# A change to a kernel

A Trainium2 kernel in raw Bass. Each change is traced through the code before it is run; then its result is given, and at the end why.

## The inputs

From the reference program:

~~~python
D_MODEL = 1024
BATCH = 1
SEQ = 512
DEPTH = 2
N_A = DEPTH // 2
N_B = DEPTH - N_A
H_A = 4
DK_A = D_MODEL // H_A
DV_A = 2 * DK_A
WIDTH_A = H_A * DV_A
CHUNK = 128
ROPE_BASE_A = 10000.0
H_B = 16
QK_NOPE = 128
QK_ROPE = 64
V_HEAD = 128
Q_LORA = 768
KV_LORA = 512
WIDTH_B = H_B * V_HEAD
Q_BLOCK = 128
ROPE_BASE_B = 10000.0
IN_A = H_A * DK_A * 2 + WIDTH_A + WIDTH_A
IN_B = Q_LORA + WIDTH_B
DEEPNORM_ALPHA = (2.0 * DEPTH) ** 0.25
DEEPNORM_BETA = (8.0 * DEPTH) ** -0.25
DEPTH_2 = 1
MIX_WIDTH = D_MODEL
POOL_WIDTH = MIX_WIDTH // 2
POOL_WINDOWS = (2, 4, 8, 16)
N_POOL_GROUPS = len(POOL_WINDOWS)
POOL_GROUP = POOL_WIDTH // N_POOL_GROUPS
NA_WIDTH = MIX_WIDTH - POOL_WIDTH
NA_HEAD_DIM = 64
NA_HEADS = NA_WIDTH // NA_HEAD_DIM
GRID_W = 64
WIN_ROWS = 8
WIN_COLS = 16
COL_BLOCK = 16
COL_BAND = 2 * WIN_COLS
N_COL_BLOCKS = GRID_W // COL_BLOCK
D_FF = 4 * D_MODEL
IN_WIDTH = POOL_WIDTH + 3 * NA_WIDTH
EPS = 1e-6
_drawn_inputs = setup_inputs
def setup_inputs(seed=0):
    out = dict(first_inputs(seed))
    for name, value in second_inputs(seed + 1).items():
        if name != "x":
            out[name + "_2"] = value
    return out
def setup_inputs(seed=0):
    import zlib
    import numpy as np
    out = dict(_drawn_inputs(seed))
    spreads = {}
    factors = {'b_q_norm': 8.0,
     'kv_norm': 8.0,
     'norm_mix_g_2': 4.723,
     'norm_mlp_g_2': 3.364,
     'final_g_2': 2.868}
    for name, (base, spread) in spreads.items():
        noise = np.random.default_rng([zlib.crc32(name.encode()), seed]).standard_normal(out[name].shape)
        drawn = base * np.exp(spread * noise) if base else spread * noise
        out[name] = __import__('jax').numpy.asarray(drawn.astype(out[name].dtype))
    for name, factor in factors.items():
        out[name] = (out[name] * factor).astype(out[name].dtype)
    return out
~~~

## The kernel

This version passes the check below. Parts that the changes do not touch are left out, as marked.

~~~python
from collections import namedtuple
from contextlib import ExitStack
import numpy as np
import concourse.bass as bass
from concourse import mybir
F32 = mybir.dt.float32
F32R = mybir.dt.float32r
BF16 = mybir.dt.bfloat16
ALU = mybir.AluOpType
ACT = mybir.ActivationFunctionType
AX = mybir.AxisListType.X
P = 128
# ... lines 13 to 22 left out
HB, NOPE, ROPE, VH = 16, 128, 64, 128
QLORA, KVLORA = 768, 512
KQ, KC = QLORA // P, KVLORA // P
PAIRS = HB // 2
# ... lines 27 to 52 left out
L0 = M0 + 4 * PAIRS
WO = L0 + 8
UP = WO + 4
END = UP + 16
# ... lines 57 to 67 left out
BO = Seven(2, 14, 14, END + 8, 8, (33, 33, 33, 33), ((2, 3), (4, 5), (6, 7), (0, 1), (2, 3), (4, 5), (6, 7)))
UPN, UA = 16, 28
DN = Seven(4, UA + 2 * UPN, 28, END + 16, 16, (36, 36, 36, 40), ((0, 1), (2, 3), (4, 5), (6, 7), (0, 1), (2, 3), (4, 5)))
PANELS = DN.w + 16
# ... lines 72 to 108 left out
def program(nc, t, out):
    with ExitStack() as ctx:
# ... lines 111 to 188 left out
            kr = sb("kr", [P, 3, SEQ], F32R, h)
# ... lines 190 to 219 left out
            br_lo = sb("br_lo", [P, 2, PK, HALF], F32R, h)
# ... lines 221 to 281 left out
        bld = xt_ld[0:4]
# ... lines 283 to 357 left out
        m_s = sem("m_s")
# ... lines 359 to 407 left out
        d_shi = sem("d_shi")
        d_slo = sem("d_slo")
# ... lines 410 to 425 left out
        def source(st):
            return oT if st is AO else bT if st is BO else hid
# ... lines 428 to 439 left out
        def operand_parts(st, d):
            hi, lo = (ar_hi, ar_lo) if st is AO else (br_hi, br_lo) if st is BO else (dr_hi, dr_lo)
            return (hi[:, d % 3], lo[:, d % 3]) if d % 3 < 2 else (s_hi2[:, :, :], s_lo2[:, :, :])
        def own_panel(st):
            return B0 if st is AO else L0 if st is BO else END
# ... lines 445 to 450 left out
        def seven_stage(st, d):
            if st is DN:
# ... lines 453 to 455 left out
        def seven_parts(st, d):
            if st is DN:
# ... lines 458 to 489 left out
        def kept(st):
            return ax if st is AO else bx if st is BO else dx
# ... lines 492 to 539 left out
        def _(sp):
# ... lines 541 to 559 left out
                    sp.dma_start(cols[:, :], t["cols"]).then_inc(aux["const"], 16)
                    head_load(h, AK)
                    head_load(h, A_B21)
                else:
                    sp.wait_ge(g_plo, 10 * h)
                    sp.wait_ge(g_sum, 3 + 4 * h - 1)
                    head_load(h, AQ)
                    sp.wait_ge(g_dlo, 8 * h - 2)
                    head_load(h, AK)
                    sp.wait_ge(g_dlo, 8 * h)
                    head_load(h, A_B11)
                sp.wait_ge(g_plo, 10 * h + 2)
                head_load(h, A_B22)
                if h:
                    sp.wait_ge(a_on, 4 * h)
                    head_load(h, A_B21)
                sp.wait_ge(g_plo, 10 * h + 6)
                head_load(h, A_B12)
            def seven_load(st, d):
                f, g = divmod(d, st.dq)
                if d >= 3:
                    sp.wait_ge(d_tlo, 2 * (st.at + d - 2))
                if g == 0 and SUMMED[f] is not None:
                    sp.wait_ge(t_sum, 16 * st.ready[SUMMED[f]])
                sp.dma_start(seven_stage(st, d)[:, 0:PAN], seven_panel(st, f, g)).then_inc(d_ld[(st.at + d) % 3], 16)
            sp.wait_ge(g_plo, 10 * HA)
            sp.wait_ge(g_sum, 3 + 4 * HA - 1)
            seven_load(AO, 0)
            sp.wait_ge(g_dlo, 8 * HA - 2)
            seven_load(AO, 1)
            sp.wait_ge(a_m, 7 * HA)
            for d in range(2, 14):
                seven_load(AO, d)
            for p in range(B0, M0 - 1):
                if p < B0 + 2:
                    sp.wait_ge(d_tlo, 2 * (AO.at + 13 + p - B0))
                load(p)
            load(M0 - 1, PAN_R)
            def store(pair):
                for e in range(2):
                    sp.wait_ge(m_og, 2 * pair + (e + 3))
                    sp.dma_start(t["o_spill"][bass.ds(2 * pair + e, 1), :, :].rearrange("a p n -> (a p) n"),
                                 gt[:, e, :]).then_inc(m_st[e], 16)
            load(M0, PANEL)
            load(M0 + 1)
            load(M0 + 2, PAN, 0, 512)
            load(M0 + 3, 1024)
            sp.wait_ge(m_ws, USED + 4)
            load(M0 + 4, PANEL, free=False)
            load(M0 + 5)
            load(M0 + 6, PAN, 0, 512)
            with sp.Fori(0, PAIRS // 2 - 1) as i:
                for s in range(2):
                    store(2 * i + s)
                    load(M0 + 4 * s + 7, 1024, 8 * i)
                    sp.wait_ge(m_ws, 8 * i + (USED + 4 * s + 8))
                    load(M0 + 4 * s + 8, PANEL, 8 * i, free=False)
                    load(M0 + 4 * s + 9, PAN, 8 * i)
                    load(M0 + 4 * s + 10, PAN, 8 * i, 512)
            store(PAIRS - 2)
            load(L0 - 1, 1024)
            def heads(c4):
                for e in range(2):
                    sp.wait_ge(m_st[e], 32 * (c4 + 1) + 16)
                sp.dma_start(bT[:, 4 * c4:4 * c4 + 4, :], t["o_spill"][4 * c4:4 * c4 + 4, :, :].rearrange(
# ... lines 625 to 633 stand in the diff
            sp.wait_ge(m_g, 4 * PAIRS + 2)
            sp.dma_start(xres[:, 0:2, :], t["x_spill"][:, 0:2, :]).then_inc(aux["x"], 16)
            sp.wait_ge(m_g, 4 * PAIRS + 4)
            seven_load(BO, 2)
            seven_load(BO, 3)
            store(PAIRS - 1)
            heads(3)
            sp.wait_ge(m_gt, 3 * PAIRS + 3)
            sp.dma_start(xres[:, 2, :], t["x_spill"][:, 2, :]).then_inc(aux["x"], 16)
            for d in range(4, 14):
                seven_load(BO, d)
            for p in range(L0, L0 + 6):
                if p < L0 + 2:
                    sp.wait_ge(d_tlo, 2 * (BO.at + 13 + p - L0))
                load(p)
            def band(hp):
                b = hp % 2
                if hp >= 2:
                    sp.wait_ge(l_blo, hp - 1)
                grid = t["v_spill"].rearrange("(r c) n -> r c n", c=GRID)
                for j in range(NBLK):
                    for half in range(2):
                        sp.dma_start(nv[:, b, 2 * j + half, :],
                                     grid[4 * half:4 * half + 4, BAND_START[j]:BAND_START[j] + BAND,
                                          hp * P:(hp + 1) * P]).then_inc(vld[b], 16)
            sp.wait_ge(vst, 16)
            band(0)
            band(1)
            load(L0 + 6)
            load(L0 + 7)
            band(2)
            band(3)
            for p in range(WO, UP):
                load(p)
            def up_load(n):
                i = n // 2
                if n == 0:
                    sp.wait_ge(e_oc, 2 * NS)
                    sp.wait_ge(l_blo, HN // 2)
                elif n < 3:
                    sp.wait_ge(w_lo, 2 * (WO + 2 + n))
                else:
                    sp.wait_ge(d_tlo, 2 * (UA + n - 2))
                to = up_set(n)[0]
                c, c2 = slice(512 * (i % 4), 512 * (i % 4) + 512), slice(1024 * (i % 2), 1024 * (i % 2) + 1024)
                if n % 2 == 0:
                    sp.dma_start(to[:, 0:512], t["usum"][0, i // 4, :, c]).then_inc(d_ld[(UA + n) % 3], 16)
                    sp.dma_start(to[:, 512:1536], t["w"][UP + 8 + i // 2, :, c2]).then_inc(d_ld[(UA + n) % 3], 16)
                else:
                    sp.dma_start(to[:, 0:512], t["w"][UP + 4 + i // 4, :, c]).then_inc(d_ld[(UA + n) % 3], 16)
                    sp.dma_start(to[:, 512:1024], t["usum"][1, i // 4, :, c]).then_inc(d_ld[(UA + n) % 3], 16)
            for n in range(2 * UPN):
                up_load(n)
            for d in range(7 * DN.dq):
                if d < 3:
                    sp.wait_ge(d_tlo, 2 * (DN.at + d - 2))
                seven_load(DN, d)
            for q in range(TT - 1):
                sp.wait_ge(r_h, 2 * TT + q + 1)
                sp.dma_start(out[q * P:(q + 1) * P, :], xres[:, q, :]).then_inc(o_st, 16)
            sp.wait_ge(r_h, 3 * TT)
            sp.dma_start(out[SEQ - P:SEQ, 0:DM - CUT], xres[:, TT - 1, 0:DM - CUT]).then_inc(o_st, 16)
            sp.wait_ge(o_st, 16 * (TT + 1))
        @block.gpsimd
        def _(pool):
# ... lines 699 to 725 left out
            def sum_step(st, i, copies, base):
                k, g = divmod(i, st.dq)
                if k == 0:
                    add_to_sum(st, 0, g, block_panel(st, 2, g), copies[0], 0)
                elif k == 1:
                    add_to_sum(st, 2, g, block_panel(st, 3, g), copies[0], 0)
                elif k == 2:
                    add_to_sum(st, 1, g, sum_panel(st, 0, g), copies[1], base + i)
                else:
                    add_to_sum(st, 3, g, sum_panel(st, 1, g), copies[1], base + i)
            def up_sum(k, g):
                pool.wait_ge(t_copy, 16 * ((12, 20)[k] + 1))
                pool.dma_start(t["usum"][k, g, :, :], t["w"][UP + g, :, 0:PAN], accum_op=ALU.add, max_dma_last_dim=8192
                               ).then_inc(t_sum, 16)
            def weights_lo(st, d):
                hi, lo = seven_parts(st, d)
                for b in range(2):
                    r = slice(b * PAN // 2, (b + 1) * PAN // 2)
                    pool.wait_ge(d_thi, 2 * (st.at + d) + b + 1)
                    pool.tensor_tensor(lo[:, r], seven_stage(st, d)[:, r], hi[:, r].bitcast(F32), ALU.subtract
                                       ).then_inc(d_tlo, 1)
            def operand_lo(st, d):
                hi, lo = operand_parts(st, d)
                pool.wait_ge(d_shi, st.op + d + 1)
                pool.tensor_tensor(lo, operand(st, d), hi.bitcast(F32), ALU.subtract).then_inc(d_slo, 1)
            def head_lo(h, j):
                hi, lo = a_parts(h, j)
                for b in range(2):
                    r = slice(b * PAN // 2, (b + 1) * PAN // 2)
                    pool.wait_ge(g_hi, 2 * (SPLITS * h + j) + b + 1)
                    pool.tensor_tensor(lo[:, r], a_staged(h, j)[:, r], hi[:, r].bitcast(F32), ALU.subtract
                                       ).then_inc(g_plo, 1)
            for c, r in enumerate(FIRST_W):
                pool.wait_ge(f_hi, c + 1)
                pool.tensor_tensor(wlo[0][:, r], stage[0][:, r], whi[0][:, r].bitcast(F32), ALU.subtract
                                   ).then_inc(g_plo if c >= 3 else f_lo, 1)
            pool.wait_ge(vs_h, 4)
            pool.tensor_tensor(vs_b[:, 0, 1], gate[:, 0:2, :].rearrange("p t (a n) -> p (t a) n", a=2),
                               vs_b[:, 0, 0].bitcast(F32), ALU.subtract).then_inc(vs_third, 1)
            for h in range(HA):
                for j in BY_POOL:
                    if h and j != A_B22:
                        head_lo(h, j)
                    if j in (A_B22, A_B11):
                        for i in SUMS_AT.get((h, j), ()):
                            if i < 4:
                                sum_step(AO, i, (4, 8), 0)
                            else:
                                add_to_sum(AO, 1 if i < 6 else 3, i % 2, sum_panel(AO, 0 if i < 6 else 1, i % 2), 8,
                                           4 if i < 6 else 6)
            pool.wait_ge(g_plo, 10 * HA)
            pool.sem_inc(w_lo, 2 * B0 - 10 * HA)
            weights_lo(AO, 0)
            pool.wait_ge(t_sum, 16 * 8)
            pool.wait_ge(w_lo, 2 * (B0 + 1))
            for p in range(B0 + 1, M0 - 1):
                split_lo(p)
                up_sum(0, p - B0 - 1)
            split_lo(M0 - 1, PAN_R)
            up_sum(0, 3)
            for k in range(4 * PAIRS):
                split_lo(M0 + k, PANEL if k % 4 == 0 else PAN)
                m = 3 * (k // 4) + k % 4
                if k % 4 == 2:
                    fourth_sum(k // 4)
                if k == 2:
                    pool.wait_ge(t_h, USED + 4)
                    pool.tensor_tensor(x_t4[1], xsum[:, 3], x_t4[0].bitcast(F32), ALU.subtract).then_inc(t_l, 1)
                if k % 4 == 3:
                    continue
                if m < 3:
                    up_sum(1, m)
                elif m == 3:
# ... lines 799 to 809 stand in the diff
                split_lo(p)
            def quarter(p, s):
                (hi, lo), r = parts(p), slice(s * PAN // 4, (s + 1) * PAN // 4)
                pool.wait_ge(w_hi, MORE + 2 * p + s // 2 + 1)
                last = pool.tensor_tensor(lo[:, r], stage[p % 2][:, r], hi[:, r].bitcast(F32), ALU.subtract)
                if s % 2:
                    last.then_inc(w_lo, 1)
            def band_lo(hp):
                b = hp % 2
                pool.wait_ge(l_bhi, hp + 1)
                if hp >= 2:
                    pool.wait_ge(e_o, 4 * (hp - 1))
                pool.tensor_tensor(nv_lo[:, b, :, :], nv[:, b, :, :], nv_hi[:, b, :, :].bitcast(F32), ALU.subtract
                                   ).then_inc(l_blo, 1)
            band_lo(0)
            for m in range(12):
                if m == 0:
                    band_lo(1)
                if m in (2, 3):
                    quarter(L0 + 6, 2 * (m - 2))
                    quarter(L0 + 6, 2 * (m - 2) + 1)
                if m == 5:
                    band_lo(2)
                if m in (6, 7):
                    quarter(L0 + 7, 2 * (m - 6))
                    quarter(L0 + 7, 2 * (m - 6) + 1)
                if m == 11:
                    band_lo(3)
            for p in range(WO + 2, UP):
                split_lo(p)
            def up_lo(n, halves=(0, 1)):
                for b in halves:
                    r = up_halves(n)[b]
                    pool.wait_ge(d_thi, 2 * (UA + n) + b + 1)
                    x, hi, lo = up_set(n)
                    pool.tensor_tensor(lo[:, r], x[:, r], hi[:, r].bitcast(F32), ALU.subtract).then_inc(d_tlo, 1)
            pool.wait_ge(d_tlo, 2 * (UA + 1))
            up_lo(1)
            up_lo(2, (0,))
            for g in range(DN.dq):
                pool.wait_ge(u_m, 4 * (g + 1))
                sum_step(DN, 3 * DN.dq + g, (36, 44), 24)
        @block.tensor
        def _(pe):
            def panel(p, nk):
                return [w[:, 0:PANEL // nk * nk if nk == KQ else PAN].rearrange("p (k n) -> p k n", k=nk)
                        for w in parts(p)]
            def need(p, n, nk, k):
                if k in (0, nk // 2):
                    pe.wait_ge(w_lo, 2 * n + (2 * p + 1 + (k > 0)))
            def tiles(p, n, nk, parts, moving, lo, hi, before, signal, ready=None):
                wh, wl = panel(p, nk)
                for m in range(lo, hi):
                    before(m)
                    for k in range(nk):
                        if m == lo:
                            need(p, n, nk, k)
                        c = slice(m * P, (m + 1) * P)
                        if ready:
                            pe.wait_ge(ready[0], k + 1)
                            pe.matmul(parts[m][:, :], wh[:, k, c], moving[0][:, k, :], start=k == 0, stop=False)
                            pe.matmul(parts[m][:, :], wl[:, k, c], moving[0][:, k, :], start=False, stop=False)
                            pe.wait_ge(ready[1], k + 1)
                            last = pe.matmul(parts[m][:, :], wh[:, k, c], moving[1][:, k, :], start=False,
                                             stop=k == nk - 1)
# ... lines 875 to 931 left out
            def seven(st, d, blocks, dst=None, c0=0, c1=512, start=False):
# ... lines 933 to 935 left out
                pe.wait_ge(d_slo, st.op + d + 1)
# ... lines 937 to 946 left out
            def seven_free(n, f, last):
                if f == 4:
                    pe.wait_ge(d_x, COPIES * n + 2)
                elif f == 5:
                    pe.wait_ge(d_x, COPIES * n + 4)
                elif f == 6:
# ... lines 953 to 1072 left out
            for d in range(13):
# ... lines 1074 to 1078 left out
                elif d == 2:
                    pe.wait_ge(a_gt, 4 * HA)
                elif g == 0 and f in (2, 3):
                    pe.wait_ge(a_ot, 4 * HA - 2 + 2 * (f % 2))
                elif g == 0 and f > 3:
# ... lines 1084 to 1124 left out
            with pe.Fori(0, PAIRS // 2) as it:
                for s in range(2):
# ... lines 1127 to 1156 left out
                    def score(e, q, i):
# ... lines 1158 to 1163 left out
                        if i == 4:
                            last.then_inc(m_s, 1)
                    def first_block(e):
# ... lines 1167 to 1170 left out
                        pe.matmul(o[:, r], qn_lo[:, e, r], kn_hi[:, e, r], start=False, stop=True).then_inc(m_s, 1)
# ... lines 1172 to 1230 left out
            for d in range(13):
                f, g = divmod(d, BO.dq)
                if g == 0 and f == 2:
                    pe.wait_ge(m_og, 2 * PAIRS + 2)
                elif g == 0 and f == 3:
                    pe.wait_ge(m_gt, 3 * PAIRS + 3)
                elif g == 0 and f >= 4:
                    seven_free(1, f, 4)
                seven(BO, d, (0, 1)).then_inc(d_pe, 1)
            seven(BO, 13, (0,)).then_inc(d_end, 1)
            turn_x(h_tok, r_h, 0, 0)
            seven(BO, 13, (1,)).then_inc(d_pe, 1)
            first_product(h_tok, r_h, 0, 2, L0, l_v, 1)
            def mix(g):
# ... lines 1245 to 1248 left out
                elif g == 2:
# ... lines 1250 to 1298 left out
            def pairs(i):
# ... lines 1300 to 1302 left out
                elif i == 0:
# ... lines 1304 to 1317 left out
            def turns(m):
                if m >= 2:
                    pe.wait_ge(e_tlo, m - 1)
                elif m == 0:
# ... lines 1322 to 1432 left out
            for d in range(7 * DN.dq - 2):
                f, g = divmod(d, DN.dq)
                if g == 0 and f in (0, 2):
                    pe.wait_ge(u_r, UPN - 1 + f // 2)
                elif g == 0 and f >= 4:
                    seven_free(2, f, 4)
                seven(DN, d, (0, 1)).then_inc(d_pe, 1)
            d = 7 * DN.dq - 2
            seven(DN, d, (0,))
            seven(DN, d + 1, (0,)).then_inc(d_end, 1)
            seven(DN, d, (1,))
            seven(DN, d + 1, (1,), c1=256).then_inc(d_end, 1)
            pe.wait_ge(d_ev, GATHERS * 2 + 16)
            seven(DN, d + 1, (1,), bank[0][:, 0:256], 256, 512, True).then_inc(d_end, 1)
        @block.scalar
        def _(act):
# ... lines 1449 to 1457 left out
            def operand_hi(st, d):
                f, g = divmod(d, st.dq)
                if d >= 3:
                    act.wait_ge(d_pe, st.op + d - 2)
                if SUM_OF[f] is not None:
                    act.wait_ge(d_sum, st.sums + (2 * UPN + 8 if st is DN else 0) + st.dq * SUM_OF[f] + g + 1)
                copy(operand_parts(st, d)[0], operand(st, d), d_shi)
# ... lines 1465 to 1483 left out
            def rounded(st, d):
                operand_hi(st, d)
# ... lines 1486 to 1491 left out
            def copy_step(h, k):
# ... lines 1493 to 1497 left out
                elif h == 2:
# ... lines 1499 to 1505 left out
            def norms(y0, ln=None, rms=None, squares_to=None, scratch=None, round_=None, next_panel=None, free=None, done=0,
# ... lines 1507 to 1562 left out
                elif rms is None:
# ... lines 1564 to 1612 left out
            def head(h):
# ... lines 1614 to 1649 left out
                if h == HA - 1:
                    act.wait_ge(a_ot, 4 * h)
                    operand_hi(AO, 0)
                    operand_hi(AO, 1)
# ... lines 1654 to 1676 left out
                else:
                    act.wait_ge(a_m, 7 * HA)
                    weights_hi(AO, 1)
                    operand_hi(AO, 2)
# ... lines 1681 to 1739 left out
                copy(q_tok[:, q, 0:512], O[q][:, :], b_qtok, small[:, 2, 4 + q:5 + q])
            for j in range(KQ):
                act.wait_ge(b_qt, j + 1)
                copy(ql_hi[:, j, :], bank[j][:, :], b_qhi, cols[:, COL_QG + j:COL_QG + j + 1])
            def pairs(it, last=False):
                for s in range(2):
                    n = 8 * it
                    p = M0 + 4 * s
                    def c(per, k):
                        return 2 * per * it + (per * s + k)
                    split_hi(p + 1, m_g, c(4, 4), PAN, n)
                    act.wait_ge(m_q, c(3, 2))
                    copy(qn_hi[:, 0, :], bank[4][:, :], m_qhi)
                    def gate_hi():
                        act.wait_ge(m_ws, c(4, USED + 3))
                        split_hi(p + 2, m_q, c(3, 3), PAN, n)
                    if (it, s) == (0, 0):
                        act.wait_ge(t_s, USED + 4)
                        copy(x_t4[0], xsum[:, 3], t_h)
                        gate_hi()
                        act.wait_ge(t_copy, 16 * 21)
                        copy_blocks(BO, 0, 1, 2, 3)
                    act.wait_ge(m_qr32, c(1, 1))
                    for e in range(2):
                        f = slice(ROPE * e, ROPE * e + ROPE)
                        copy(qr[f, e, :], rtmp[f, 0, :], m_qhi)
                    act.wait_ge(m_q, c(3, 3))
                    copy(qn_hi[:, 1, :], bank[5][:, :], m_qhi)
                    for m in range(2):
                        act.wait_ge(m_kv, c(4, m + 1))
                        copy(kn_hi[:, m, :], bank[m][:, :], m_kvhi)
                    for m in range(2):
                        if m == 1 and (it, s) != (0, 0):
                            gate_hi()
                        act.wait_ge(m_kv, c(4, m + 3))
                        copy(vb_hi[:, 2 * m:2 * m + 2, :].rearrange("p t n -> p (t n)"), bank[2 + m][:, :], m_kvhi)
                    def exps(e):
                        for i, q in enumerate(Q_ORDER):
                            w = (q + 1) * P
                            at = q * (q + 1) // 2 * P
                            act.wait_ge(m_nb, c(8, 4 * e + i + 1))
                            act.activation(prob[:, at:at + w], bank[4 + q][:, 0:w], ACT.Exp, scale=-1.0,
                                           bias=sm[:, 1, 4 * e + q:4 * e + q + 1],
                                           accum_out=sm[:, 2, 4 * e + q:4 * e + q + 1]).then_inc(m_exp, 1)
                    def turned(e, b):
                        w = (512, 384, 384)[b]
                        act.wait_ge(m_t, c(6, 3 * e + b + 1))
                        copy(pt_hi[:, (0, 512, 896)[b]:(0, 512, 896)[b] + w], bank[1 + e + b][:, 0:w], m_pthi)
                    def tanh(m, r, src):
                        act.wait_ge(m_st[m], 32 * it + (16 * s + 16))
                        act.activation(gt[:, m, r], src, ACT.Tanh, scale=0.5).then_inc(m_th, 1)
                    def next_hi(b):
                        act.wait_ge(m_g, c(4, 7))
                        if last and s == 1:
                            if b == 0:
                                weights_hi(BO, 0)
                        else:
                            split_hi(p + 4, None, 0, PANEL, n, (b,))
                    exps(0)
                    act.wait_ge(m_g, c(4, 5))
                    act.wait_ge(m_gt, c(3, 3))
                    copy(gate_kept[:, 0:SEQ], bank[1][:, :], m_k)
                    act.wait_ge(m_ws, c(4, USED + 4))
                    split_hi(p + 3, m_kv, c(4, 4), PAN, n)
                    if (it, s) == (0, 0):
# ... lines 1805 to 1821 stand in the diff
                        if (1, 2, 4, 5)[d // 4] == 2 * it + s:
                            if d % 8 == 0:
                                act.wait_ge(t_copy, 16 * (29 + d))
                            act.dma_start(sum_panel(DN, (0, 2, 1, 3)[d // 4], d % 4),
# ... lines 1826 to 1833 stand in the diff
                if d == 4 * BO.dq:
                    for c4 in range(2, 4):
                        act.wait_ge(bld[c4], 32)
                rounded(BO, d)
                if d == 7:
                    act.wait_ge(m_og, 2 * PAIRS + 2)
                    act.dma_start(rows2[:, :, :], t["ln"][1]).then_inc(aux["rows2"], 16)
                    act.dma_start(grow[:, :], t["grow"][0]).then_inc(aux["grow"], 16)
            act.activation(eps[:, 3:4], eps[:, 1:2], ACT.Sqrt)
            norms(TT, ln=1, rms=0, squares_to=h_tok, scratch=mixT[:, 0:4, :].rearrange("p (t a) n -> p t (a n)", a=2),
                  round_=2, next_panel=L0, free=d_pe, free1=d_pe, done=BO.at + 13)
            act.wait_ge(r_h, TT)
            act.dma_start(grow[:, :], t["grow"][1]).then_inc(aux["grow"], 16)
            act.dma_start(wp[:, :, :], t["wp"]).then_inc(aux["wp"], 16)
            act.dma_start(mixT[:, 0:2, :], t["static"]).then_inc(aux["static"], 16)
            act.dma_start(edge[:, :, :], t["edge"]).then_inc(aux["edge"], 16)
            act.dma_start(bias[:, :, :, :], t["bias"]).then_inc(aux["bias"], 16)
            split_hi(L0 + 2, d_pe, BO.at + 14)
            act.wait_ge(aux["wp"], 16)
            for q in range(TT):
                act.wait_ge(l_v, q + 1)
                copy(v_tok[:, q, :], E[q][:, :], l_vt)
            act.wait_ge(half_done, 3)
            copy(wp_hi[:, :, :], wp[:, :, :], l_w)
            split_hi(L0 + 3, l_v, TT)
            act.wait_ge(l_vt, TT)
            act.dma_start(t["v_spill"].rearrange("(t p) n -> p t n", p=P), v_tok[:, :, :]).then_inc(vst, 16)
            def static(b):
                act.wait_ge(aux["static"], 16)
                for e in range(2):
                    other = slice(DHN * (1 - e), DHN * (1 - e) + DHN)
                    for a in range(2):
                        copy(nz[b][other, 1 + 2 * a, e, :], mixT[other, a, :], l_mk)
            def band_hi(hp):
                b = hp % 2
                act.wait_ge(vld[b], 128 * (hp // 2 + 1))
                if hp >= 2:
                    act.wait_ge(e_o, 4 * (hp - 1))
                copy(nv_hi[:, b, :, :], nv[:, b, :, :], l_bhi)
            def padded(g):
                act.wait_ge(l_u, g + 1)
                copy(upad[g][:, PAD:PAD + SEQ], bank[(1, 3, 0, 1)[g]][:, :], l_up)
            def pooled_hi(g):
                act.wait_ge(l_pool, g + 1)
                if g:
                    act.wait_ge(l_mix, g)
                copy(pool_hi[:, :], win[:, 0, 0:SEQ], l_phi)
            def mixed(g):
                act.wait_ge(l_mk, 8)
                act.wait_ge(l_mix, g + 1)
                copy(mixT[:, g, :], bank[(2, 3, 2, 2)[g]][:, :], l_mo, cols[:, COL_PS + g:COL_PS + g + 1])
            def queries(hp):
                z = nz[hp % 2]
                act.wait_ge(l_q, 2 * hp + 1)
                for e in range(2):
                    f = slice(DHN * e, DHN * e + DHN)
                    copy(by_block(z[f, 0, e, :]), from_rows(bank[0][f, :]), l_qhi)
                for e in range(2):
                    f = slice(DHN * e, DHN * e + DHN)
                    act.wait_ge(l_qhi, 4 * hp + e + 1)
                    copy(z[f, 1, e, :], z[f, 0, e, :].bitcast(F32), l_dup)
            def keys(hp):
                z = nz[hp % 2]
                act.wait_ge(l_q, 2 * hp + 2)
                for e in range(2):
# ... lines 1899 to 2014 left out
            for i in range(1, UPN):
# ... lines 2016 to 2018 left out
                elif i >= 2:
# ... lines 2020 to 2026 left out
            for d in range(7 * DN.dq):
                f, g = divmod(d, DN.dq)
                if f == 0:
                    act.wait_ge(u_s, 5 * (4 * g + 3) + 4)
                elif f == 4:
                    act.wait_ge(u_s, 5 * UPN)
                act.wait_ge(u_m, 2 * UPN - (d < 2))
                rounded(DN, d)
                if d == 1:
                    keep_eighth(UPN - 1)
                elif d == 2:
# ... lines 2038 to 2068 left out
        def _(dve):
# ... lines 2070 to 2075 left out
            def combine(st, d):
# ... lines 2077 to 2082 left out
                elif f == 2:
                    ins = dve.tensor_tensor(a21, a22, a21, ALU.subtract)
                elif f == 3:
                    ins = dve.tensor_tensor(x, x, a22, ALU.add)
                elif f == 5:
# ... lines 2088 to 2091 left out
            def operand_lo(st, d):
                hi, lo = operand_parts(st, d)
                dve.wait_ge(d_shi, st.op + d + 1)
                lo_of(lo, operand(st, d), hi, d_slo)
            def weights_lo(st, d):
                dve.wait_ge(d_tlo, 2 * (st.at + d))
                hi, lo = seven_parts(st, d)
                for b in range(2):
                    r = slice(b * PAN // 2, (b + 1) * PAN // 2)
                    dve.wait_ge(d_thi, 2 * (st.at + d) + b + 1)
                    lo_of(lo[:, r], seven_stage(st, d)[:, r], hi[:, r], d_tlo)
            def remainders(st, d):
                operand_lo(st, d)
# ... lines 2105 to 2110 left out
            def gathers(st, n, d):
                wide = st is DN
                dq, x, y = st.dq, kept(st)[:, 0], kept(st)[:, 1]
                def onto(q, c, src, op, first=False, last=False):
# ... lines 2115 to 2117 left out
                    elif last:
# ... lines 2119 to 2177 left out
            def norms(ln=None, rms=None, gb=None, centred=None, result=None, round_=None, panel=None):
# ... lines 2179 to 2183 left out
                def gather(q, columns=(0, 1)):
# ... lines 2185 to 2195 left out
                    st = (AO, BO)[ln]
# ... lines 2197 to 2200 left out
                    elif q == 2:
                        dve.wait_ge(d_end, ln + 1)
                    elif q == 3:
# ... lines 2204 to 2290 left out
                elif rms is None:
# ... lines 2292 to 2310 left out
                else:
# ... lines 2312 to 2314 left out
                    gathers(BO, 1, 13)
# ... lines 2316 to 2401 left out
            def head(h):
# ... lines 2403 to 2481 left out
                if h == HA - 1:
                    operand_lo(AO, 0)
                    operand_lo(AO, 1)
# ... lines 2485 to 2514 left out
                if h == HA - 1:
                    combine(AO, 2)
                    weights_lo(AO, 1)
# ... lines 2518 to 2534 left out
            dve.wait_ge(d_slo, AO.at + 2)
# ... lines 2536 to 2614 left out
            def pairs(it, last=False, first=False):
                for s in range(2):
# ... lines 2617 to 2637 left out
                    for m in range(2):
                        dve.wait_ge(m_kvhi, c(4, m + 1))
                        lo_of(kn_lo[:, m, :], bank[m][:, :], kn_hi[:, m, :], m_kvlo)
                    if not first or s == 1:
                        first_sums()
                    for m in range(2):
                        dve.wait_ge(m_kvhi, c(4, m + 3))
                        lo_of(vb_lo[:, 2 * m:2 * m + 2, :].rearrange("p t n -> p (t n)"), bank[2 + m][:, :],
                              vb_hi[:, 2 * m:2 * m + 2, :].rearrange("p t n -> p (t n)"), m_kvlo)
                    def softmax(e):
                        for i, q in enumerate(Q_ORDER):
                            x, w = 4 * e + q, (q + 1) * P
                            dve.wait_ge(m_s, c(8, 4 * e + i + 1))
                            added = mask[:, SEQ - w:]
                            if q == 0:
                                own.mark(dve.tensor_tensor(q0sum[:, :], bank[4][:, P:2 * P], added, ALU.add))
                                own.settle()
                                added = q0sum[:, :]
                            dve.memset(sm[:, 0, x:x + 1], 0.0)
                            dve.tensor_tensor_reduce(bank[4 + q][:, 0:w], bank[4 + q][:, 0:w], added,
                                                     scale=-SCALE_B, scalar=-MASKED, op0=ALU.add, op1=ALU.min,
                                                     accum_out=sm[:, 1, x:x + 1]).then_inc(m_nb, 1)
                        for i, q in enumerate(Q_ORDER):
                            x = 4 * e + q
                            at, w = q * (q + 1) // 2 * P, (q + 1) * P
                            dve.wait_ge(m_exp, c(8, 4 * e + i + 1))
                            own.mark(dve.reciprocal(sm[:, 3, x:x + 1], sm[:, 2, x:x + 1]))
                            own.settle()
                            dve.tensor_scalar(prob[:, at:at + w], prob[:, at:at + w], sm[:, 3, x:x + 1], 0.5,
                                              ALU.mult, ALU.mult).then_inc(m_p, 1)
                    def turned(e, b):
                        r = slice((0, 512, 896)[b], (512, 896, 1280)[b])
                        dve.wait_ge(m_pthi, c(6, 3 * e + b + 1))
                        lo_of(pt_lo[:, r], bank[1 + e + b][:, 0:r.stop - r.start], pt_hi[:, r], m_ptlo)
                    kept = [gate_kept[:, HALF * i:HALF * i + HALF] for i in range(3)]
                    def add_up(i):
                        to, y = ((0, bank[0][:, first_t]), (1, kept[0]), (2, bank[0][:, second_t]),
                                 (0, bank[0][:, second_t]), (1, bank[5][:, first_t]))[i]
                        dve.tensor_tensor(kept[to], kept[1] if i == 2 else kept[to], y, ADD).then_inc(m_u, 1)
                    def gates(i, m, r, src):
                        dve.wait_ge(m_th, c(3, i + 1))
                        dve.scalar_tensor_tensor(out=gt[:, m, r], in0=gt[:, m, r], scalar=1.0, in1=src,
                                                 op0=ALU.add, op1=ALU.mult).then_inc(m_gt, 1)
                    def gated(e, src):
                        dve.wait_ge(m_o, c(2, e + 1))
                        dve.wait_ge(m_gt, c(3, e + 5))
                        dve.tensor_tensor(gt[:, e, :], src[:, :], gt[:, e, :], ALU.mult).then_inc(m_og, 1)
                    softmax(0)
                    dve.wait_ge(m_k, c(1, USED + 1))
                    dve.wait_ge(m_g, c(4, 6))
                    add_up(0)
                    dve.wait_ge(m_u, c(5, USED + 1))
                    add_up(1)
                    for b in range(3):
                        turned(0, b)
                    softmax(1)
                    dve.wait_ge(m_g, c(4, 7))
                    dve.wait_ge(m_u, c(5, USED + 2))
                    add_up(2)
                    for b in range(3):
                        turned(1, b)
                    dve.wait_ge(m_g, c(4, 8))
                    add_up(3)
                    gates(0, 0, first_t, bank[0][:, first_t])
                    gates(1, 0, second_t, kept[0])
# ... lines 2703 to 2710 stand in the diff
            own.n -= 2 * 15
            with dve.Fori(1, PAIRS // 2 - 1) as it:
                own.enter(it, 2 * 15)
# ... lines 2714 to 2725 stand in the diff
                gathers(BO, 1, d)
                if d in (3, 4):
                    dve.wait_ge(bld[d - 1], 32)
                remainders(BO, d)
            remainders(BO, 13)
            dve.wait_ge(aux["rows2"], 16)
            dve.wait_ge(aux["grow"], 16)
            norms(ln=1, rms=0, gb=rows2, centred=h_tok, result=h_tok, round_=2, panel=L0)
            dve.wait_ge(l_w, 1)
            lo_of(wp_lo[:, :, :], wp[:, :, :], wp_hi[:, :, :], l_wl)
            for u in (upad_a, upad_b):
                own.mark(dve.memset(u[:, :, 0:PAD], 0.0))
                own.mark(dve.memset(u[:, :, PAD + SEQ:], 0.0))
            own.settle()
            dve.wait_ge(aux["edge"], 16)
            dve.wait_ge(vst, 16)
            def pooled(g, first=0, last=4):
                if first == 0:
                    dve.wait_ge(l_up, g + 1)
                    if g:
                        dve.wait_ge(l_plo, g)
                for level in range(g + 1):
                    back = 1 if level == 0 else 2 ** (level - 1)
                    ahead = 0 if level == 0 else back
                    lo, hi = (back, SEQ + 2 * PAD - ahead) if level == 0 else (lo + back, hi - ahead)
                    src = upad[g] if level == 0 else win[:, (g + level) % 2, :]
                    dst = win[:, (g + 1 + level) % 2, :]
                    if first <= level < last:
                        own.mark(dve.tensor_tensor(dst[:, lo:hi], src[:, lo - back:hi - back],
                                                   src[:, lo + ahead:hi + ahead], ALU.add))
                        own.settle()
                if last <= g:
                    return
                u = upad[g][:, PAD:PAD + SEQ]
                own.mark(dve.tensor_tensor(dst[:, PAD:2 * PAD], dst[:, PAD:2 * PAD], edge[:, g, 0:PAD], ALU.mult))
                own.mark(dve.tensor_tensor(dst[:, SEQ:SEQ + PAD], dst[:, SEQ:SEQ + PAD], edge[:, g, PAD:], ALU.mult))
                own.settle()
                dve.scalar_tensor_tensor(out=win[:, 0, 0:SEQ], in0=dst[:, PAD:PAD + SEQ], scalar=1.0 / WINDOWS[g],
                                         in1=u, op0=ALU.mult, op1=ALU.subtract).then_inc(l_pool, 1)
            def pooled_lo(g):
                dve.wait_ge(l_phi, g + 1)
                lo_of(pool_lo[:, :], win[:, 0, 0:SEQ], pool_hi[:, :], l_plo)
            def queries(hp):
                z = nz[hp % 2]
                for e in range(2):
                    f, other = (slice(DHN * x, DHN * x + DHN) for x in (e, 1 - e))
                    dve.wait_ge(l_qhi, 4 * hp + e + 1)
                    lo_of(by_block(z[other, 0, e, :]), from_rows(bank[0][f, :]), by_block(z[f, 0, e, :]), l_qlo)
            def keys(hp):
                z = nz[hp % 2]
                for e in range(2):
                    f, other = (slice(DHN * x, DHN * x + DHN) for x in (e, 1 - e))
                    dve.wait_ge(l_qhi, 4 * hp + e + 3)
                    lo_scaled(z[f, 3, e, :], bank[1][f, :], SCALE_N, z[f, 2, e, :], l_qlo)
            def normalise(m):
                dve.wait_ge(e_exp, 2 * m + 2)
                dve.reciprocal(nsm[:, m % 3, 2, :], nsm[:, m % 3, 1, :]).then_inc(e_rc, 1)
                dve.wait_ge(e_rc, m + 1)
                for e in range(2):
                    dve.tensor_scalar(nt[:, m % 3, e, :], nt[:, m % 3, e, :], nsm[:, m % 3, 2, e:e + 1], None, ALU.mult
                                      ).then_inc(e_p, 1)
            def turned(m):
                dve.wait_ge(e_thi, m + 1)
                if m >= 2:
                    dve.wait_ge(e_o, m - 1)
# ... lines 2791 to 2875 left out
            for i in range(1, UPN):
# ... lines 2877 to 2881 left out
                elif i == 2:
# ... lines 2883 to 2891 left out
            remainders(DN, 0)
            remainders(DN, 1)
            eighths(UPN - 1)
            for d in range(2, 7 * DN.dq):
                if d == DN.dq - 1:
                    dve.wait_ge(u_m, 2 * UPN)
                    dve.wait_ge(u_s, 5 * UPN)
                gathers(DN, 2, d)
                if d == 26:
                    dve.wait_ge(d_pe, DN.op + 24)
                    for a in range(2):
                        w = xres[:, a, 512:DM]
                        dve.tensor_tensor(w, w, bank[DN.banks[5][a]][:, :], SUB).then_inc(n_x, 1)
                remainders(DN, d)
# ... lines 2906 to 2912 left out
            dve.tensor_tensor(w, w, bank[DN.banks[6][0]][:, :], ADD).then_inc(n_x, 1)
            scale_row(2)
            dve.wait_ge(d_end, 4)
            dve.tensor_tensor(xres[:, q, 0:512], xres[:, q, 0:512], bank[DN.banks[6][1]][:, :], ALU.add).then_inc(n_x, 1)
# ... lines 2917 to 2936 left out
def kernel(**inputs):
# ... lines 2938 to 2953 left out
    for n in range(PAIRS):
# ... lines 2955 to 3036 left out
~~~

## The check

Each version is built for the chip and then run in the instruction-level simulator with its race detector on. The run must end, and the outputs must be finite and agree with the reference within bounds. A version can fail by a data race, a semaphore race, a deadlock, NaN or inf, wrong values, a read of memory that it has not written, or a refusal by the build. The simulator fills memory that was never written with NaN and refuses most reads of bytes that still belong to an earlier tile.

## Change 1, to the kernel above

~~~diff
--- before.py
+++ after.py
@@ -625,9 +625,9 @@
                     "k p n -> p k n")).then_inc(bld[c4], 16)
             sp.wait_ge(m_kv, 4 * PAIRS)
             heads(0)
-            heads(1)
             sp.wait_ge(m_ws, USED + 4 * PAIRS)
             seven_load(BO, 0)
+            heads(1)
             sp.wait_ge(w_lo, 2 * L0)
             seven_load(BO, 1)
             heads(2)
@@ -799,11 +799,14 @@
                     up_sum(1, 3)
                 if 5 <= m < 13:
                     sum_step(BO, m - 5, (28, 28), 16)
-                elif m >= 13:
+                elif 13 <= m < 23:
                     sum_step(DN, m - 13, (36, 44), 24)
                 if k == 0:
                     gate_sums()
+            pool.wait_ge(m_s, 8 * PAIRS)
+            operand_lo(BO, 0)
             weights_lo(BO, 0)
+            sum_step(DN, 10, (36, 44), 24)
             sum_step(DN, 11, (36, 44), 24)
             pool.wait_ge(w_lo, 2 * (L0 + 2))
             for p in range(L0 + 2, L0 + 6):
@@ -1805,17 +1808,20 @@
                         act.wait_ge(t_l, USED + 4)
                     for b in range(3):
                         turned(0, b)
+                    if last and s == 1:
+                        act.wait_ge(bld[0], 32)
+                        operand_hi(BO, 0)
                     exps(1)
                     next_hi(0)
                     for b in range(3):
                         turned(1, b)
                     next_hi(1)
+                    if last and s == 1:
+                        act.wait_ge(bld[1], 32)
+                        operand_hi(BO, 1)
                     act.wait_ge(m_u, c(5, USED + 4))
                     tanh(0, first_t, bank[0][:, first_t])
                     tanh(0, second_t, gate_kept[:, 0:HALF])
-                    if last and s == 1:
-                        act.wait_ge(bld[0], 32)
-                        operand_hi(BO, 0)
                     act.wait_ge(m_u, c(5, USED + 5))
                     tanh(1, slice(0, SEQ), gate_kept[:, HALF:])
                     for d in range(16):
@@ -1826,8 +1832,6 @@
                                           block_panel(DN, (0, 2, 3, 1)[d // 4], d % 4)).then_inc(t_copy, 16)
             for it in range(PAIRS // 2):
                 pairs(it, it == PAIRS // 2 - 1)
-            act.wait_ge(bld[1], 32)
-            operand_hi(BO, 1)
             act.wait_ge(m_g, 4 * PAIRS + 4)
             weights_hi(BO, 1)
             for d in range(2, 14):
@@ -2703,8 +2707,6 @@
                     gated(0, bank[1])
                     dve.wait_ge(m_g, c(4, 8))
                     add_up(4)
-                    if last and s == 1:
-                        operand_lo(BO, 0)
                     gates(2, 1, slice(0, SEQ), gate_kept[:, HALF:])
                     gated(1, bank[7])
             pairs(0, first=True)
@@ -2714,12 +2716,13 @@
                 pairs(it)
             own.leave(PAIRS // 2 - 1)
             pairs(PAIRS // 2 - 1, True)
+            dve.wait_ge(d_slo, BO.op + 1)
             operand_lo(BO, 1)
             dve.wait_ge(m_g, 4 * PAIRS + 4)
+            weights_lo(BO, 1)
             for c4 in range(2):
                 dve.wait_ge(bld[c4], 32)
             combine(BO, 2)
-            weights_lo(BO, 1)
             for d in range(2, 13):
                 if d == 8:
                     dve.wait_ge(aux["x"], 64)
~~~

### Trace

1. Hunks in order.
   - SP: `heads(1)` (bT blocks 4–7, `bld[1]`) moves behind the `m_ws` wait and `seven_load(BO, 0)`.
   - Pool: DN sum 10 leaves the loop. After it come `wait_ge(m_s, 8 * PAIRS)`, `operand_lo(BO, 0)` (writes `br_lo[:, 0]`, increments `d_slo`), `weights_lo(BO, 0)`, and sums 10 and 11.
   - ACT: in the last pair `operand_hi(BO, 0)` goes before `exps(1)` and `operand_hi(BO, 1)` after `next_hi(1)`. The old call sites go.
   - DVE: `operand_lo(BO, 0)` is removed, a `d_slo` wait is added, and `weights_lo(BO, 1)` precedes `combine(BO, 2)`.

2. Can ACT wait for ever on `bld[1]`? `heads(1)` waits `m_st[e]` >= 32*2+16 = 80, which is an early pair's store. SP has already passed `store(PAIRS - 2)` by then. It next needs `m_kv` 32 and `m_ws` USED+32. ACT itself waits `m_ws` at `c(4, USED + 4)` = 24+4+USED+4 = USED+32 before `split_hi(p + 3...)`, ahead of both new waits. `m_kv` 32 is also what ACT waits at `c(4, m + 3)`, m=1: 28+4 = 32. Neither needs ACT beyond the new wait.

3. Does `seven_load(BO, 0)` now stall `heads(1)`? With d=0 there is no `d_tlo` wait. At worst it needs `t_sum` >= 16*33. Sums with base 24 give 33 once DN i=8 is done, at m=21, k=28. The new range 13..22 still performs i=0..9, so 34 sums finish in the loop. The loop's splits need ACT only through `split_hi(p + 3)`, already passed. No cycle arises.

4. Sum bookkeeping: k reaches 31, and the largest m with k%4 != 3 is 23. The old loop did i=0..10; the new one does 0..9, then 10 and 11 follow in order. The copies they need, 36 and 44, come from ACT in pairs up to index 5. DN's ready value of 36 is still reached by the same total. Closed.

5. Pool's `m_s` count: DVE waits `c(8, 4 * e + i + 1)`; it=3, s=1, e=1, i=3 gives 48+8+4+4 = 64 = 8*PAIRS. So 64 is the last score block of the last pair and can be reached. Those scores need neither BO remainder nor BO weights. `weights_lo(BO, 0)` waits `d_thi` from `next_hi`, after `m_g` `c(4, 7)`. PE's later work in the pair shows no printed need of Pool. No deadlock appears.

6. Is `br_lo[:, 0]` free when Pool writes it? Both `kr` and `br_lo` are allocated from `h`, and an overlap is possible. `kr` is score data. The Trainium skill's TensorE page says MATMULs complete in program order, so `m_s` = 64 covers every earlier score read. Other buffers at those addresses and the addresses themselves are left out, so nothing printed shows a clash.

7. Is `br_hi` free earlier? ACT writes half 0 after `turned(0, 2)`, and half 1 after `turned(1, 2)`. Its declaration is left out. Scores for e=1 may still be running at the first write, and no new score wait protects it. This stays a residual risk, without a printed overlap.

8. Are the sources present? ACT waits `bld[0]` and `bld[1]` at 32 before its copies, matching the former thresholds. Pool reads `operand(BO, 0)` after `d_shi` BO.op+1, which follows ACT's `bld[0]` wait. Its inputs are SBUF, and `tensor_tensor` with subtract is already used on Pool. bT part 1 is filled later than before, so its old contents live no shorter.

9. Is `d_slo` ambiguous with two writers? Pool gives BO.op+1. DVE first does `dve.wait_ge(d_slo, BO.op + 1)`, then `operand_lo(BO, 1)` gives BO.op+2. PE's wait for d=0 can only be met by Pool's increment, and d=1 by both. Without the wait this would race; with it the order is fixed.

10. `d_tlo`: Pool adds two for BO 0. DVE's `weights_lo(BO, 1)` starts with `wait_ge(d_tlo, 2 * (st.at + d))`, so that order holds. Its `d_thi` comes from ACT's `weights_hi(BO, 1)`, placed before `rounded(BO, 2)`, so it does not need the postponed `combine`. `seven_load(BO, 1)` waits `w_lo` 2*L0, produced by Pool's pair loop. No cycle. The `m_g` 4*PAIRS+4 wait still precedes this write.

11. `d_shi` remains ACT-only, 0 then 1. `operand_hi` for d<3 has no `d_pe` wait, and both d have f=0, so any `d_sum` need is that of the same block row. ACT's later tanh results feed DVE `gates`, and neither bld load depends on those (`heads(0)` and `heads(1)` need stores of pairs up to 3).

12. Forecast: every counted wait closes, and the shared semaphore is ordered. The riskiest new access is Pool's early write of `br_lo[:, 0]`, held by `pool.wait_ge(m_s, 8 * PAIRS)`. The remaining doubt is a race on unprinted placement of `br_hi` or `br_lo`. A pass is the more likely result.

Verdict before the run: it passes the check (chance of passing: 73 in 100).

### Result

The version passed the check. It also gave the right result on a Trainium2 chip.

## Why change 1 passed

A near version failed with a data race:

~~~text
RaceCondition: Single-core race (core 0)
WRITE(br_lo) without proper synchronization with prior op READ(kr) which is PE instruction #4260, but this WRITE is only synchronized with PE instructions through #4256.
Prior Instruction I-3986 :  PE Matmult out=[dt.float32@bank7_set:[[512, 128], [1, 512]]] in=[dt.float32r@kr_set:[[1536, 128], [1, 512]], dt.float32r@qr_set+896:[[1024, 128], [1, 128]]] start_tensor_calc=False stop_tensor_calc=False tile_size=(128, 128) tile_position=(0, 0) 
[cut]
~~~

From that version to this one:

~~~diff
--- before.py
+++ after.py
@@ -804,4 +804,5 @@
                 if k == 0:
                     gate_sums()
+            pool.wait_ge(m_s, 8 * PAIRS)
             operand_lo(BO, 0)
             weights_lo(BO, 0)
~~~

The riskiest move is the first remainder of BO. In the near version Pool, once past its loop, writes `br_lo[:, 0]` as soon as ACT has run `operand_hi(BO, 0)`, which now stands before `exps(1)`. At that point ACT has waited for the first head's turned blocks and for `bld[0]`, but for no score of the second head, so those scores may still be reading `kr`.

The message shows that `br_lo` and `kr` share bytes: WRITE(br_lo) against READ(kr) by PE instruction #4260, with PE ordered only through #4256. The matmul goes to bank 7 and reads `qr_set+896`, likely the second head's q = 3 block.

The only difference is `pool.wait_ge(m_s, 8 * PAIRS)`. The last pair's highest count is 48 + 8 + 4 + 4 = 64, which is 8 * 8. The increment sits on a score group's last matmul, and the TensorE page says that matmuls complete in program order, so 64 covers every score read. The deciding rule, that a write to shared bytes must be ordered after the last read, comes from the message.

Before the change, DVE did this write after `softmax(1)`, whose own `m_s` waits reach 64. Moving it to Pool lost that protection, and the new wait restores it. On `d_slo`, `dve.wait_ge(d_slo, BO.op + 1)` keeps the two writers in order.

The trace in hindsight. The forecast was right. Step 6 decided it, with step 5's count of 64: it named the possible `kr` and `br_lo` overlap and the wait that closes it. The near version's message confirms that overlap. Steps 6 and 7 left the placement of other buffers open, since those lines are left out. The run reported no race on `br_hi`, which settles that doubt for the simulator; the chip run gave the right result but does not prove the ordering. Step 11 left any `d_sum` need unshown; the run ended, so no deadlock arose there.

To carry over. When a write into reused SBUF moves to another engine and earlier in time, list the waits that the old engine had already passed, and check that the new engine waits for the last reader of the buffer sharing those bytes.
